# A change to a kernel

A Trainium2 kernel in Tile for eight cores. Each change is traced through the code before it is run; then its result is given, and at the end why.

## The inputs

From the reference program:

~~~python
D_MODEL = 2048
BATCH = 1
SEQ = 512
DEPTH = 1
CONV_WIDTH = D_MODEL // 2
ATTN_WIDTH = D_MODEL - CONV_WIDTH
DIFF_HEAD_DIM = 64
V_HEAD_DIM = 2 * DIFF_HEAD_DIM
N_DIFF_HEADS = ATTN_WIDTH // V_HEAD_DIM
CONV_KERNEL = 31
D_FF = -(-8 * D_MODEL // (3 * 256)) * 256
IN_WIDTH = 2 * CONV_WIDTH + 3 * ATTN_WIDTH
Q_BLOCK = 128
EPS = 1e-6
LN_EPS = 1e-5
kernel_name = "hymba_conformer_conv_diff_attn_swiglu"
_first_inputs = setup_float32
_narrow_inputs = setup_float32
~~~

The reference program's inputs, by name, type and shape, before any split over the cores:

~~~text
x: bfloat16 [1, 512, 2048]
norm1_g: bfloat16 [1, 2048]
w_in: bfloat16 [1, 2048, 5120]
conv_w: bfloat16 [1, 31, 1024]
conv_b: bfloat16 [1, 1024]
conv_ln_g: bfloat16 [1, 1024]
conv_ln_b: bfloat16 [1, 1024]
lam_q1: bfloat16 [1, 64]
lam_k1: bfloat16 [1, 64]
lam_q2: bfloat16 [1, 64]
lam_k2: bfloat16 [1, 64]
subln_g: bfloat16 [1, 128]
w_out: bfloat16 [1, 2048, 2048]
norm2_g: bfloat16 [1, 2048]
w_gate: bfloat16 [1, 2048, 5632]
w_up: bfloat16 [1, 2048, 5632]
w_down: bfloat16 [1, 5632, 2048]
final_g: bfloat16 [2048]
~~~

## The kernel

This version passes the check below.

~~~python
import numpy as np
import ml_dtypes
import concourse.bass as bass
import concourse.tile as tile
from concourse import mybir
BF = mybir.dt.bfloat16
F32 = mybir.dt.float32
AF = mybir.ActivationFunctionType
OP = mybir.AluOpType
AX = mybir.AxisListType
MESH = ("core_a", "core_b", "hbm")
GROUPS = [list(range(8))]
EPS = 1e-6
LN_EPS = 1e-5
def input_shard_spec():
    return {
        "conv_w": (None, None, MESH),
        "conv_b": (None, MESH),
        "conv_ln_g": (None, MESH),
        "conv_ln_b": (None, MESH),
        "norm2_g": (None, MESH),
        "w_out": (None, None, MESH),
        "w_gate": (None, None, MESH),
        "w_up": (None, None, MESH),
        "w_down": (None, MESH, None),
    }
def _constants():
    p = np.arange(128)
    ident = np.eye(128, dtype=np.float32)
    mask = np.where(p[None, :] <= p[:, None], 0.0, -1e30).astype(np.float32)
    sel = np.zeros((128, 8, 128), np.float32)
    for r in range(8):
        for t in range(16):
            for g in range(8):
                sel[16 * r + t, g, 8 * t + g] = 1.0
    rep = np.zeros((128, 128), np.float32)
    for g in range(8):
        rep[g, g::8] = 1.0
    grp = (p[:, None] // 8 == p[None, :] // 8).astype(np.float32)
    selb = np.zeros((128, 4, 128), np.float32)
    for i in range(4):
        selb[i, i] = 1.0
        selb[4 + i, i] = 1.0
    small = np.concatenate([ident, mask, rep, selb.reshape(128, 512)], 1).astype(ml_dtypes.bfloat16)
    return small, sel.reshape(128, 1024).astype(ml_dtypes.bfloat16), grp
def kernel(tc, ins, outs):
    nc = tc.nc
    V, A, PE, PO, SP = nc.vector, nc.scalar, nc.tensor, nc.gpsimd, nc.sync
    out = outs[0]
    c_small, c_sel, c_grp = _constants()
    d_small = nc.inline_tensor(c_small, name="c_small")
    d_sel = nc.inline_tensor(c_sel, name="c_sel")
    d_grp = nc.inline_tensor(c_grp, name="c_grp")
    with (
        tc.sbuf_pool(name="w", bufs=1) as wp,
        tc.sbuf_pool(name="o1", bufs=1) as o1,
        tc.sbuf_pool(name="o2", bufs=1) as o2,
        tc.sbuf_pool(name="o3", bufs=1) as o3,
        tc.sbuf_pool(name="o4", bufs=1) as o4,
        tc.sbuf_pool(name="o5", bufs=1) as o5,
        tc.sbuf_pool(name="s", bufs=1) as sp,
        tc.sbuf_pool(name="r", bufs=2) as rp,
        tc.psum_pool(name="acc", bufs=4) as pacc,
        tc.psum_pool(name="tp", bufs=2) as ptp,
        tc.psum_pool(name="sc", bufs=2) as psc,
    ):
        pid = SP.partition_id()
        pidv = V.partition_id()
        w_in = o2.tile([128, 16, 5, 128], BF, name="w_in", offset=0)
        w_out = wp.tile([128, 16, 256], BF, name="w_out")
        w_g = wp.tile([128, 16, 2, 704], BF, name="w_g")
        w_m = wp.tile([128, 16, 2, 64], BF, name="w_m")
        xt = o1.tile([128, 2, 2048], BF, name="xt", offset=0)
        xown = wp.tile([128, 4, 256], BF, name="xown")
        small = wp.tile([128, 3, 128], BF, name="small")
        selb = wp.tile([8, 4, 128], BF, name="selb")
        sel = wp.tile([128, 8, 128], BF, name="sel")
        grp = wp.tile([128, 128], F32, name="grp")
        vecs = wp.tile([6, 128], BF, name="vecs")
        vecw = wp.tile([31, 128], BF, name="vecw")
        vec1 = wp.tile([16, 128], BF, name="vec1")
        lamv = wp.tile([1, 4, 64], BF, name="lamv")
        fg8 = wp.tile([8, 256], BF, name="fg8")
        ident, maskt, rep = small[:, 0, :], small[:, 1, :], small[:, 2, :]
        x = ins["x"]
        win_v = ins["w_in"][0, :, :].rearrange("(t p) (j c) -> p t j c", p=128, j=5)
        A.dma_start(out=small[:, 0, :], in_=d_small[:, 0:128])
        A.dma_start(out=vec1[:], in_=ins["norm1_g"][:, :].flatten().rearrange("(a b) -> a b", b=128))
        A.dma_start(out=xt[:, 1, :], in_=x[0, 128:256, :])
        A.dma_start(out=vecw[:], in_=ins["conv_w"][0, :, :])
        for t in range(1):
            for c in range(2):
                SP.dma_start(out=xt[:, t, 1024 * c:1024 * c + 1024], in_=x[0, t * 128:(t + 1) * 128, 1024 * c:1024 * c + 1024])
        row = 0
        for nm, n, eng in (("norm2_g", 2, PO), ("conv_b", 1, PO), ("conv_ln_g", 1, PO), ("conv_ln_b", 1, PO), ("subln_g", 1, PO)):
            eng.dma_start(out=vecs[row:row + n, :], in_=ins[nm][:, :].flatten().rearrange("(a b) -> a b", b=128))
            row += n
        PO.dma_start(out=selb[:].rearrange("p a b -> p (a b)"), in_=d_small[0:8, 384:896])
        PO.dma_start(out=small[:, 1:3, :].rearrange("p a b -> p (a b)"), in_=d_small[:, 128:384])
        def load_in(js, n):
            for k in range(0, 16, n):
                for j in range(js.start, js.stop):
                    SP.dma_start(out=w_in[:, k:k + n, j, :], in_=win_v[:, k:k + n, j, bass.ds(pid * 128, 128)])
        xown_v = x[0, :, :].rearrange("(t p) c -> p t c", p=128)
        SP.dma_start(out=xown[:, 2:4, :], in_=xown_v[:, 2:4, bass.ds(pid * 256, 256)])
        load_in(slice(0, 2), 4)
        load_in(slice(2, 4), 4)
        for i, nm in enumerate(("lam_q1", "lam_k1", "lam_q2", "lam_k2")):
            SP.dma_start(out=lamv[:, i, :], in_=ins[nm][:, :])
        load_in(slice(4, 5), 4)
        def load_late():
            PO.memset(w_out[0:1, 0, 0:2], 0.0)
            SP.dma_start(out=w_out[:], in_=ins["w_out"][0, :, :].rearrange("(t p) c -> p t c", p=128))
            SP.dma_start(out=xown[:, 0:2, :], in_=xown_v[:, 0:2, bass.ds(pid * 256, 256)])
            SP.dma_start(out=fg8[:], in_=ins["final_g"][:].rearrange("(a b) -> a b", b=256))
            SP.dma_start(out=sel[:].rearrange("p a b -> p (a b)"), in_=d_sel[:, :])
            SP.dma_start(out=grp[:], in_=d_grp[:, :])
        def load_gu(q, js, gate=True):
            for j in js:
                nm = ("w_gate", "w_up")[j]
                if gate:
                    PO.memset(w_g[0:1, 4 * q, j, 0:2], 0.0)
                SP.dma_start(out=w_g[:, 4 * q:4 * q + 4, j, :],
                             in_=ins[nm][0, 512 * q:512 * q + 512, :].rearrange("(t p) c -> p t c", p=128))
        xT = o1.tile([128, 16, 256], BF, name="xT", offset=16384)
        xTb = o1.tile([128, 8, 2, 256], BF, name="xTb", offset=24576)
        xTv = [xT[:], xTb[:].rearrange("p a b c -> p (a b) c")]
        xTo = sp.tile([128, 2, 256], BF, name="xTo")
        ss_src = sp.tile([128, 2], F32, name="ss_src")
        ss_dst = sp.tile([128, 8, 2], F32, name="ss_dst")
        g1o = sp.tile([128, 2], F32, name="g1o")
        junko = sp.tile([128, 256], BF, name="junko")
        junk = o3.tile([128, 2048], BF, name="junk", offset=0)
        ssx = sp.tile([128, 4], F32, name="ssx")
        rsx = sp.tile([128, 4], F32, name="rsx")
        sv = sp.tile([128, 53], F32, name="sv")
        g1, g2, conv_b, ln_g, ln_b, subg, cw = (sv[:, 0:16], sv[:, 16:18], sv[:, 18:19], sv[:, 19:20],
                                                sv[:, 20:21], sv[:, 21:22], sv[:, 22:53])
        cwh = sp.tile([128, 31], F32, name="cwh")
        lnh = sp.tile([128, 2], F32, name="lnh")
        sub8 = sp.tile([128, 1], F32, name="sub8")
        diag = sp.tile([128, 31, 128], BF, name="diag")
        ones = sp.tile([128, 128], BF, name="ones")
        lams = sp.tile([128, 2], F32, name="lams")
        nlam = sp.tile([128, 1], F32, name="nlam")
        fg = sp.tile([128, 256], F32, name="fg")
        hpad = sp.tile([128, 542], BF, name="hpad")
        qT = sp.tile([128, 512], BF, name="qT")
        kT = sp.tile([128, 512], BF, name="kT")
        vt = sp.tile([128, 4, 128], BF, name="vt")
        H = range(2)
        mixT = [[o4.tile([128, 8, 256], BF, name=f"mixT{h}{i}", offset=8192 * h + 4096 * i) for i in range(2)] for h in H]
        hT = [o5.tile([128, 8, 2, 256], BF, name=f"hT{h}", offset=8192 * h) for h in H]
        st_src = [sp.tile([128, 4], F32, name=f"st_src{h}") for h in H]
        st_dst = [sp.tile([128, 8, 4], F32, name=f"st_dst{h}") for h in H]
        xs_src = [sp.tile([128, 2], F32, name=f"xs_src{h}") for h in H]
        xs_dst = [sp.tile([128, 8, 2], F32, name=f"xs_dst{h}") for h in H]
        avg = sp.tile([128, 2], BF, name="avg")
        mconv = [sp.tile([128, 256], BF, name=f"mconv{h}") for h in H]
        mattn = [sp.tile([128, 256], BF, name="mattn")] * 2
        hown = [sp.tile([128, 2, 256], BF, name=f"hown{h}") for h in H]
        fin_src = {}
        V.memset(ones[:], 1.0)
        V.memset(avg[:, 0:1], 1.0 / 1024)
        V.memset(avg[:, 1:2], 1.0 / 2048)
        V.memset(hpad[:, 0:30], 0.0)
        nhalf = sp.tile([128, 4], F32, name="nhalf")
        V.memset(nhalf[:], -0.5)
        def pw(o, i):
            PO.tensor_tensor(out=o, in0=i, in1=nhalf[:, 0:i.shape[1]], op=OP.pow)
        hl = sp.tile([128, 8], BF, name="hl")
        hlx = sp.tile([128, 8], BF, name="hlx")
        V.memset(hlx[:], 0.0)
        def tpf(name):
            return ptp.tile([128, 512], F32, name=name, tag="tp")
        def acc(name):
            return pacc.tile([128, 512], F32, name=name, tag="acc")
        def tps():
            return ptp.tile([128, 1024], BF, name="tpb", tag="tp")
        def scb(name):
            return psc.tile([128, 512], F32, name=name, tag="sc")
        def prep_g1():
            p = tps()
            PE.transpose(p[:, 0:16], vec1[:], ident[0:16, 0:16])
            V.tensor_copy(out=sv[:, 0:16], in_=p[:, 0:16])
        def prep_cw():
            p = tps()
            PE.transpose(p[:, 0:31], vecw[:], ident[0:31, 0:31])
            V.tensor_copy(out=sv[:, 22:53], in_=p[:, 0:31])
            V.tensor_scalar(out=cwh[:], in0=cw, scalar1=0.5, scalar2=None, op0=OP.mult)
        def prep_vec():
            p = tps()
            PE.transpose(p[:, 0:6], vecs[:], ident[0:6, 0:6])
            V.tensor_copy(out=sv[:, 16:22], in_=p[:, 0:6])
            V.tensor_scalar(out=lnh[:], in0=sv[:, 19:21], scalar1=0.5, scalar2=None, op0=OP.mult)
            V.tensor_scalar(out=sub8[:], in0=subg, scalar1=0.8, scalar2=None, op0=OP.mult)
        def prep_lam():
            pl = tpf("pl")
            PE.matmul(pl[:, 0:256], lhsT=ones[0:1, :], rhs=lamv[:].rearrange("p a b -> p (a b)"), start=True, stop=True)
            lsb = rp.tile([128, 4, 64], F32, name="lsb", tag="f32", bufs=6)
            V.tensor_copy(out=lsb[:].rearrange("p a b -> p (a b)"), in_=pl[:, 0:256])
            lamt = rp.tile([128, 4, 64], F32, name="lamt", tag="f32", bufs=6)[:, 0:2, :]
            for i in range(2):
                V.tensor_tensor(out=lamt[:, i, :], in0=lsb[:, 2 * i, :], in1=lsb[:, 2 * i + 1, :], op=OP.mult)
            V.reduce_sum(out=lams[:], in_=lamt, axis=AX.X)
            le = rp.tile([128, 2], F32, name="le")
            A.activation(out=le[:], in_=lams[:], func=AF.Exp)
            V.tensor_tensor(out=nlam[:], in0=le[:, 1:2], in1=le[:, 0:1], op=OP.subtract)
            V.tensor_scalar(out=nlam[:], in0=nlam[:], scalar1=-0.2, scalar2=None, op0=OP.add)
        def prep_fg():
            pf = tpf("pf")
            PE.matmul(pf[:, 0:256], lhsT=rep[0:8, :], rhs=fg8[:], start=True, stop=True)
            A.copy(out=fg[:], in_=pf[:, 0:256])
        def prep_diag(js, eng):
            for j in js:
                eng.tensor_scalar(out=diag[:, j, :], in0=ident, scalar1=cw[:, j:j + 1], scalar2=0.5, op0=OP.mult, op1=OP.mult)
        def hilo(v, n, hl):
            V.tensor_copy(out=hl[:, 0:n], in_=v)
            V.tensor_tensor(out=hl[:, 4:4 + n], in0=v, in1=hl[:, 0:n], op=OP.subtract)
        def hl_row(hl):
            p = tps()
            PE.transpose(p[0:8, 0:128], hl[:], ident)
            row = rp.tile([8, 128], BF, name="row")
            A.copy(out=row[:], in_=p[0:8, 0:128])
            return row
        def bcast(ps, row, n):
            for i in range(n):
                PE.matmul(ps[:, 128 * i:128 * i + 128], lhsT=selb[:, i, :], rhs=row[:], start=True, stop=True)
        def norm_x(t):
            A.activation(out=junk[:], in_=xt[:, t, :], func=AF.Square, accum_out=ssx[:, t:t + 1])
        def rs_x(h):
            v = rsx[:, 2 * h:2 * h + 2]
            if h == 1:
                V.reduce_sum(out=ssx[:, 2:4], in_=ss_dst[:].rearrange("p r f -> p f r"), axis=AX.X)
            V.tensor_scalar(out=v, in0=ssx[:, 2 * h:2 * h + 2], scalar1=1.0 / 2048, scalar2=EPS, op0=OP.mult, op1=OP.add)
            pw(v, v)
        def rs_xb(h):
            rs_xhl(h)
            rs_xrow()
        def rs_xhl(h):
            hilo(rsx[:, 2 * h:2 * h + 2], 2, hlx)
        def rs_xrow():
            lst["x"] = hl_row(hlx)
        def rs_x2(h):
            ps = tpf("prx")
            bcast(ps, lst["x"], 2)
            A.copy(out=rsb[:, 256 * h:256 * h + 256], in_=ps[:, 0:256])
        def xpose(t, hf):
            xpose_cp(t, hf, xpose_pe(t, hf))
        def xpose_pe(t, hf):
            p = pacc.tile([128, 1024], BF, name="xp", tag="acc")
            pv = p[:].rearrange("p (k t) -> p k t", k=8)
            for i in range(8):
                kt = 8 * hf + i
                PE.transpose(pv[:, i, :], xt[:, t, 128 * kt:128 * kt + 128], ident)
            return pv
        def xpose_cp(t, hf, pv):
            ks = slice(8 * hf, 8 * hf + 8)
            V.tensor_tensor(out=xT[:, ks, 128 * t:128 * t + 128], in0=pv,
                            in1=g1[:, ks].unsqueeze(2).to_broadcast([128, 8, 128]), op=OP.mult)
        def own_x():
            p = tps()
            for t in range(2):
                for ct in range(2):
                    PE.transpose(p[:, 256 * ct + 128 * t:256 * ct + 128 * t + 128], xown[:, 2 + t, 128 * ct:128 * ct + 128], ident)
            V.tensor_copy(out=g1o[:], in_=sv[:, bass.ds(pidv * 2, 2)])
            for ct in range(2):
                V.tensor_scalar(out=xTo[:, ct, :], in0=p[:, 256 * ct:256 * ct + 256], scalar1=g1o[:, ct:ct + 1], scalar2=None, op0=OP.mult)
            for t in range(2):
                A.activation(out=junko[:], in_=xown[:, 2 + t, :], func=AF.Square, accum_out=ss_src[:, t:t + 1])
        def own_send(cc, sem):
            inc = cc.remote_dma_broadcast_einops(xTb[:].rearrange("p a b c -> p a (b c)"), xTo[:].rearrange("p b c -> p (b c)"),
                                                 remote_sem=sem, repeat="R p f -> S p R f")
            inc += cc.remote_dma_broadcast_einops(ss_dst[:], ss_src[:], remote_sem=sem, repeat="R p f -> S p R f")
            cc.wait_inc(sem, inc, acquire=[xTb[:], ss_dst[:]])
        def in_mm(h, kt, js):
            for j in js:
                if j < 4:
                    bank, o = inp[h][j // 2], 256 * (j % 2)
                    PE.matmul(bank[:, o:o + 256], lhsT=w_in[:, kt, j, :], rhs=xTv[h][:, kt, :],
                              start=kt == 0 and j % 2 == 0, stop=kt == 15, skip_group_check=True)
                else:
                    for t in range(2):
                        ts = slice(128 * t, 128 * t + 128)
                        PE.matmul(inp[h][2][:, 128 * t:128 * t + 128], lhsT=xTv[h][:, kt, ts], rhs=w_in[:, kt, 4, :],
                                  start=kt == 0 and t == 0, stop=kt == 15, skip_group_check=True)
        def fin_ag(h):
            p = inp[h][0]
            hs = slice(256 * h, 256 * h + 256)
            gs = rp.tile([128, 256], F32, name="gs", tag="f32", bufs=6)
            V.tensor_tensor(out=gs[:], in0=p[:, 256:512], in1=rsb[:, hs], op=OP.mult)
            th = rp.tile([128, 256], F32, name="th", tag="f32", bufs=6)
            A.activation(out=th[:], in_=gs[:], func=AF.Tanh, scale=0.5)
            ar = rp.tile([128, 256], F32, name="ar", tag="f32", bufs=6)
            V.tensor_tensor(out=ar[:], in0=p[:, 0:256], in1=rsb[:, hs], op=OP.mult)
            V.scalar_tensor_tensor(out=hpad[:, 30 + 256 * h:286 + 256 * h], in0=th[:], scalar=1.0, in1=ar[:],
                                   op0=OP.add, op1=OP.mult)
        def fin_qk(h):
            hs = slice(256 * h, 256 * h + 256)
            for j, dst in enumerate((qT, kT)):
                V.tensor_tensor(out=dst[:, hs], in0=inp[h][1][:, 256 * j:256 * j + 256], in1=rsb[:, hs], op=OP.mult)
        def fin_v(h):
            for t in range(2):
                g = 2 * h + t
                A.activation(out=vt[:, g, :], in_=inp[h][2][:, 128 * t:128 * t + 128], func=AF.Copy, scale=rsx[:, g:g + 1])
        inp = {}
        cst = {}
        lst = {}
        NPE = (31, 21)
        side = {}
        def conv_dve(h, lo, hi):
            if lo == NPE[h]:
                side[h] = rp.tile([128, 256], F32, name="cd", bufs=1)
            cd = side[h]
            for j in range(lo, hi):
                src = hpad[:, j + 256 * h:j + 256 * h + 256]
                if j == NPE[h]:
                    V.tensor_scalar(out=cd[:], in0=src, scalar1=cwh[:, j:j + 1], scalar2=conv_b, op0=OP.mult, op1=OP.add)
                else:
                    V.scalar_tensor_tensor(out=cd[:], in0=src, scalar=cwh[:, j:j + 1], in1=cd[:], op0=OP.mult, op1=OP.add)
        def conv(h, lo, hi):
            if lo == 0:
                cst[h] = acc("pc")
            pc = cst[h]
            for j in range(lo, hi):
                PE.matmul(pc[:, 0:256], lhsT=diag[:, j, :], rhs=hpad[:, j + 256 * h:j + 256 * h + 256],
                          start=j == 0, stop=j == NPE[h] - 1)
        def conv_evac(h):
            pc = cst[h]
            c32 = rp.tile([128, 256], F32, name="c32", tag="f32", bufs=6)
            c16 = [rp.tile([128, 256], BF, name=f"c16{i}", bufs=1) for i in range(2)]
            if h in side:
                V.tensor_tensor(out=c32[:], in0=side[h][:], in1=pc[:, 0:256], op=OP.add)
                A.activation(out=c16[1][:], in_=c32[:], func=AF.Square)
                A.copy(out=c16[0][:], in_=c32[:])
            else:
                A.activation(out=c16[1][:], in_=pc[:, 0:256], func=AF.Square, bias=conv_b)
                A.activation(out=c16[0][:], in_=pc[:, 0:256], func=AF.Identity, bias=conv_b)
                A.activation(out=c32[:], in_=pc[:, 0:256], func=AF.Identity, bias=conv_b)
            cst[h] = (c32, c16, pc)
        def conv_stats(h, cc, sem):
            c32, c16, pc = cst[h]
            ps = tpf("pst")
            for i in range(2):
                for t in range(2):
                    PE.matmul(ps[:, 2 * i + t:2 * i + t + 1], lhsT=c16[i][:, 128 * t:128 * t + 128], rhs=avg[:, 0:1], start=True, stop=True)
            V.tensor_copy(out=st_src[h][:], in_=ps[:, 0:4])
            inc = cc.remote_dma_broadcast_einops(st_dst[h][:], st_src[h][:], remote_sem=sem, repeat="R p f -> S p R f")
            cc.wait_inc(sem, inc, acquire=[st_dst[h][:]])
        def conv_ln_a(h):
            tk = rp.tile([128, 4], F32, name="tk")
            m2 = rp.tile([128, 2], F32, name="m2")
            V.reduce_sum(out=tk[:], in_=st_dst[h][:].rearrange("p r f -> p f r"), axis=AX.X)
            V.tensor_tensor(out=m2[:], in0=tk[:, 0:2], in1=tk[:, 0:2], op=OP.mult)
            V.tensor_tensor(out=m2[:], in0=tk[:, 2:4], in1=m2[:], op=OP.subtract)
            V.tensor_scalar(out=m2[:], in0=m2[:], scalar1=0.0, scalar2=LN_EPS, op0=OP.max, op1=OP.add)
            pw(tk[:, 2:4], m2[:])
            lst[h] = tk
        def conv_ln_b(h):
            tk = lst[h]
            V.scalar_tensor_tensor(out=tk[:, 0:2], in0=tk[:, 0:2], scalar=-1.0, in1=tk[:, 2:4], op0=OP.mult, op1=OP.mult)
            hilo(tk[:], 4, hl)
        def conv_ln_t(h):
            lst["row"] = hl_row(hl)
        def conv_ln_c(h):
            c32, c16, pc = cst[h]
            ps = tpf("pst3")
            bcast(ps, lst["row"], 4)
            d = rp.tile([128, 256], F32, name="d", tag="f32", bufs=6)
            V.tensor_tensor(out=d[:], in0=ps[:, 256:512], in1=c32[:], op=OP.mult)
            V.tensor_tensor(out=d[:], in0=ps[:, 0:256], in1=d[:], op=OP.add)
            V.tensor_scalar(out=d[:], in0=d[:], scalar1=lnh[:, 0:1], scalar2=lnh[:, 1:2], op0=OP.mult, op1=OP.add)
            lst[h] = d
        def conv_ln_d(h, cc, sem):
            d = lst[h]
            t2 = rp.tile([128, 256], F32, name="t2", tag="f32", bufs=6)
            A.activation(out=t2[:], in_=d[:], func=AF.Tanh)
            V.scalar_tensor_tensor(out=mconv[h][:], in0=t2[:], scalar=1.0, in1=d[:], op0=OP.add, op1=OP.mult)
            inc = cc.remote_dma_broadcast_einops(mixT[h][0][:], mconv[h][:], remote_sem=sem, repeat="R p f -> S p R f")
            cc.wait_inc(sem, inc, acquire=[mixT[h][0][:]])
        ast = {}
        def scores(qt):
            scores_mm(qt)
            scores_sm(qt)
        def scores_mm(qt):
            n = 128 * (qt + 1)
            ps = [acc("s0"), acc("s1")] if qt != 2 else [scb("s0"), scb("s1")]
            for c in range(2):
                r = slice(64 * c, 64 * c + 64)
                PE.matmul(ps[c][:, 0:n], lhsT=qT[r, 128 * qt:128 * qt + 128], rhs=kT[r, 0:n], start=True, stop=False)
            for c in range(2):
                PE.matmul(ps[c][:, n - 128:n], lhsT=ident, rhs=maskt, start=False, stop=True)
            ast[qt] = ps
        def scores_sm(qt):
            ps = ast[qt]
            n = 128 * (qt + 1)
            mx = rp.tile([128, 2], F32, name="mx")
            pr = rp.tile([128, 2, 512], BF, name="pr")
            ssum = rp.tile([128, 2], F32, name="ssum")
            rc = rp.tile([128, 2], F32, name="rc")
            for c in range(2):
                V.reduce_max(out=mx[:, c:c + 1], in_=ps[c][:, 0:n], axis=AX.X)
            V.tensor_scalar(out=mx[:], in0=mx[:], scalar1=-0.125, scalar2=None, op0=OP.mult)
            for c in range(2):
                A.activation(out=pr[:, c, 0:n], in_=ps[c][:, 0:n], func=AF.Exp, bias=mx[:, c:c + 1], scale=0.125,
                             accum_out=ssum[:, c:c + 1])
            ast[qt] = (pr, rc, ssum)
        def probs(qt):
            n = 128 * (qt + 1)
            pr, rc, ssum = ast[qt]
            dgp = rp.tile([128, 128], BF, name="dgp")
            V.reciprocal(out=rc[:], in_=ssum[:])
            V.scalar_tensor_tensor(out=rc[:, 1:2], in0=rc[:, 1:2], scalar=ssum[:, 0:1], in1=nlam[:], op0=OP.mult, op1=OP.mult)
            V.tensor_scalar(out=dgp[:], in0=ident, scalar1=rc[:, 1:2], scalar2=None, op0=OP.mult)
            ast[qt] = (pr, rc, dgp)
        def pT(qt):
            pr, rc, dgp = ast[qt]
            n = qt + 1
            p = tpf("paT")
            for b in range(n):
                bs = slice(128 * b, 128 * b + 128)
                PE.matmul(p[:, bs], lhsT=pr[:, 0, bs], rhs=ident, start=True, stop=False)
                PE.matmul(p[:, bs], lhsT=pr[:, 1, bs], rhs=dgp[:], start=False, stop=True)
            aT = rp.tile([128, 4, 128], BF, name="aT")
            A.copy(out=aT[:, 0:n, :].rearrange("p a b -> p (a b)"), in_=p[:, 0:128 * n])
            ast[qt] = (aT, rc)
        def pv(qt):
            aT, rc = ast[qt]
            n = qt + 1
            if qt % 2 == 0:
                ast["po"] = scb("po")
            po = ast["po"][:, 128 * (qt % 2):128 * (qt % 2) + 128]
            for b in range(n):
                PE.matmul(po, lhsT=aT[:, b, :], rhs=vt[:, b, :], start=b == 0, stop=b == n - 1)
            if qt % 2 == 0:
                ast["so"] = rp.tile([128, 2], F32, name="so")
            so = ast["so"][:, qt % 2:qt % 2 + 1]
            jo = rp.tile([128, 128], BF, name="jo")
            on = rp.tile([128, 128], BF, name="on")
            A.activation(out=jo[:], in_=po, func=AF.Square, scale=rc[:, 0:1], accum_out=so)
            ast[qt] = (po, so, on, rc)
        def pv_rs(h):
            so = ast["so"]
            V.tensor_scalar(out=so[:], in0=so[:], scalar1=1.0 / 128, scalar2=EPS, op0=OP.mult, op1=OP.add)
            pw(so[:], so[:])
        def pvn(qt):
            po, so, on, rc = ast[qt]
            V.tensor_scalar(out=on[:], in0=po, scalar1=so, scalar2=rc[:, 0:1], op0=OP.mult, op1=OP.mult)
            ast[qt] = on
        def oT(qt):
            p = tps()
            PE.transpose(p[:, 0:128], ast[qt][:], ident)
            h, q = qt // 2, qt % 2
            V.tensor_scalar(out=mattn[h][:, 128 * q:128 * q + 128], in0=p[:, 0:128], scalar1=sub8[:], scalar2=None, op0=OP.mult)
        def attn_send(h, cc, sem):
            inc = cc.remote_dma_broadcast_einops(mixT[h][1][:], mattn[h][:], remote_sem=sem, repeat="R p f -> S p R f")
            cc.wait_inc(sem, inc, acquire=[mixT[h][1][:]])
        rst = {}
        xst = {}
        def out_proj(h, part, first):
            if first:
                rst[h] = [acc("pout"), acc("pout")]
            for ct in range(2):
                ps = rst[h][ct]
                if first:
                    for t in range(2):
                        PE.matmul(ps[:, 128 * t:128 * t + 128], lhsT=xown[:, 2 * h + t, 128 * ct:128 * ct + 128], rhs=ident,
                                  start=t == 0, stop=False, skip_group_check=True)
                for kt in range(8 * part, 8 * part + 8):
                    PE.matmul(ps[:, 0:256], lhsT=w_out[:, kt, 128 * ct:128 * ct + 128], rhs=mixT[h][part][:, kt - 8 * part, :],
                              start=False, stop=not first and kt % 8 == 7, skip_group_check=True)
        def x2_evac(h):
            pss = rst[h]
            x2 = rp.tile([128, 2, 256], BF, name="x2", bufs=1)
            sq = rp.tile([128, 2, 256], BF, name="sq", bufs=1)
            V.tensor_scalar(out=hown[h][:, 0, :], in0=pss[0][:, 0:256], scalar1=g2[:, 0:1], scalar2=None, op0=OP.mult)
            A.activation(out=hown[h][:, 1, :], in_=pss[1][:, 0:256], func=AF.Copy, scale=g2[:, 1:2])
            for ct in range(2):
                A.activation(out=sq[:, ct, :], in_=pss[ct][:, 0:256], func=AF.Square)
            for ct in range(2):
                V.tensor_copy(out=x2[:, ct, :], in_=pss[ct][:, 0:256])
            xst[h] = (x2, sq)
        def x2_send(h, cc, sem):
            xst["inc"] = cc.remote_dma_broadcast_einops(hT[h][:].rearrange("p a b c -> p a (b c)"),
                                                 hown[h][:].rearrange("p b c -> p (b c)"),
                                                 remote_sem=sem, repeat="R p f -> S p R f")
        def x2_stats(h, cc, sem):
            x2, sq = xst[h]
            inc = xst["inc"]
            ps = tpf("pxs")
            for t in range(2):
                for ct in range(2):
                    PE.matmul(ps[:, t:t + 1], lhsT=sq[:, ct, 128 * t:128 * t + 128], rhs=avg[:, 1:2], start=ct == 0, stop=ct == 1)
            A.copy(out=xs_src[h][:], in_=ps[:, 0:2])
            inc += cc.remote_dma_broadcast_einops(xs_dst[h][:], xs_src[h][:], remote_sem=sem, repeat="R p f -> S p R f")
            cc.wait_inc(sem, inc, acquire=[hT[h][:], xs_dst[h][:]])
        def x2_tok(h):
            x2, sq = xst[h]
            p = tps()
            for t in range(2):
                for ct in range(2):
                    PE.transpose(p[:, 256 * t + 128 * ct:256 * t + 128 * ct + 128], x2[:, ct, 128 * t:128 * t + 128], ident)
            V.tensor_copy(out=x2tok[:, 2 * h:2 * h + 2, :].rearrange("p a b -> p (a b)"), in_=p[:, 0:512])
        def x2_rs(h):
            tk = rp.tile([128, 2], F32, name="tkx")
            V.reduce_sum(out=tk[:], in_=xs_dst[h][:].rearrange("p r f -> p f r"), axis=AX.X)
            V.tensor_scalar(out=tk[:], in0=tk[:], scalar1=EPS, scalar2=None, op0=OP.add)
            pw(tk[:], tk[:])
            rst[h] = tk
        def x2_rs_b(h):
            x2_rs_hl(h)
            x2_rs_row()
        def x2_rs_hl(h):
            hilo(rst[h][:], 2, hlx)
        def x2_rs_row():
            xst["row"] = hl_row(hlx)
        def x2_rs_c(h):
            row = xst["row"]
            ps = tpf("pxr2")
            bcast(ps, row, 2)
            rs = rp.tile([128, 256], F32, name="rs")
            A.copy(out=rs[:], in_=ps[:, 0:256])
            rst[h] = rs
        gst = {}
        def gu(h, c):
            gu_mm(h, c)
            gu_ev(h, c)
        def gu_mm(h, c, js=H, ks=range(16)):
            hv = hT[h][:].rearrange("p a b c -> p (a b) c")
            if 0 in js and 0 in ks:
                gst[h, c] = acc("pgu")
            ps = gst[h, c]
            if c < 5:
                for j in js:
                    for kt in range(16):
                        PE.matmul(ps[:, 256 * j:256 * j + 256], lhsT=w_g[:, kt, j, 128 * c:128 * c + 128], rhs=hv[:, kt, :],
                                  start=kt == 0, stop=kt == 15)
            else:
                for kt in ks:
                    PE.matmul(ps[:, 0:256], lhsT=w_m[:, kt, :, :].rearrange("p a b -> p (a b)"), rhs=hv[:, kt, :], start=kt == 0, stop=kt == 15)
        def gu_t(t, c):
            h, o = t // 2, 128 * (t % 2)
            hv = hT[h][:].rearrange("p a b c -> p (a b) c")
            ps = acc("pgt")
            for j in range(2):
                for kt in range(16):
                    PE.matmul(ps[:, 128 * j:128 * j + 128], lhsT=w_g[:, kt, j, 128 * c:128 * c + 128], rhs=hv[:, kt, o:o + 128],
                              start=kt == 0, stop=kt == 15)
            rsl = rst[h][:, o:o + 128]
            gp, tg, up = (rp.tile([128, 256], F32, name=nm, tag="f32", bufs=6)[:, 0:128] for nm in ("gp", "tg", "up"))
            V.tensor_tensor(out=gp, in0=ps[:, 0:128], in1=rsl, op=OP.mult)
            A.activation(out=tg, in_=gp, func=AF.Tanh, scale=0.5)
            V.scalar_tensor_tensor(out=up, in0=ps[:, 128:256], scalar=0.5, in1=rsl, op0=OP.mult, op1=OP.mult)
            V.scalar_tensor_tensor(out=gp, in0=tg, scalar=1.0, in1=gp, op0=OP.add, op1=OP.mult)
            V.tensor_tensor(out=act[:, c, 128 * t:128 * t + 128], in0=gp, in1=up, op=OP.mult)
        def gu_ev(h, c):
            rs = rst[h]
            hs = slice(256 * h, 256 * h + 256)
            ps = gst[h, c]
            if c < 5:
                n, gsl, usl = 128, ps[:, 0:256], ps[:, 256:512]
                rsl = rs[:]
            else:
                n, gsl, usl = 64, ps[0:64, 0:256], ps[64:128, 0:256]
                rsl = rs[64:128, :]
            gp = rp.tile([128, 256], F32, name="gp", tag="f32", bufs=6)
            tg = rp.tile([128, 256], F32, name="tg", tag="f32", bufs=6)
            up = rp.tile([128, 256], F32, name="up", tag="f32", bufs=6)
            V.tensor_tensor(out=gp[0:n, :], in0=gsl, in1=rs[0:n, :], op=OP.mult)
            A.activation(out=tg[0:n, :], in_=gp[0:n, :], func=AF.Tanh, scale=0.5)
            if c < 5:
                V.scalar_tensor_tensor(out=up[:], in0=usl, scalar=0.5, in1=rsl, op0=OP.mult, op1=OP.mult)
            else:
                up2 = rp.tile([128, 256], F32, name="up2", bufs=1)
                V.scalar_tensor_tensor(out=up2[64:128, :], in0=usl, scalar=0.5, in1=rsl, op0=OP.mult, op1=OP.mult)
                A.copy(out=up[0:64, :], in_=up2[64:128, :])
            V.scalar_tensor_tensor(out=gp[0:n, :], in0=tg[0:n, :], scalar=1.0, in1=gp[0:n, :], op0=OP.add, op1=OP.mult)
            PO.tensor_tensor(out=act[0:n, c, hs], in0=gp[0:n, :], in1=up[0:n, :], op=OP.mult)
            if c == 5:
                A.copy(out=act[64:128, c, hs], in_=act[0:64, c, hs])
        def down(t, a, mid=None):
            ts = slice(128 * t, 128 * t + 128)
            pss = [acc("pd"), acc("pd")]
            last5 = t == 0 and a == 0
            def five():
                for b in range(2):
                    PE.matmul(pss[b][:], lhsT=act[64 * b:64 * b + 64, 5, ts], rhs=w_d5[64 * b:64 * b + 64, a, :],
                              start=not last5, stop=last5)
            if not last5:
                five()
            order = [(b, kt) for b in range(2) for kt in range(5)]
            if a == 0:
                order = [(b, kt) for b in range(2) for kt in range(4)] + [(0, 4), (1, 4)]
            for b, kt in order:
                q = 2 * a + b
                PE.matmul(pss[b][:], lhsT=act[:, kt, ts], rhs=w_d[:, kt, 512 * q:512 * q + 512],
                          start=last5 and kt == 0, stop=not last5 and kt == 4)
            if last5:
                five()
            for b in range(2):
                q = 2 * a + b
                o = part[t][:, 512 * q:512 * q + 512]
                if t == 3:
                    V.tensor_tensor(out=o, in0=pss[b][:], in1=zpad[:, 512 * q:512 * q + 512], op=OP.add)
                elif b == 0:
                    A.copy(out=o, in_=pss[b][:])
                else:
                    V.tensor_copy(out=o, in_=pss[b][:])
                if mid is not None and b == 0:
                    mid()
            if t < 3 and a == 1:
                dst = part[t][:, bass.ds(pidv * 256, 256)]
                V.tensor_tensor(out=dst, in0=dst, in1=x2tok[:, t, :], op=OP.add)
        def rs_send(t, cc, sem):
            inc = cc.remote_dma_broadcast_einops(rec[t][:], part[t][:], remote_sem=sem, rearrange="R (S t) (g c) -> S (t g) R c",
                                                 sizes=dict(g=8))
            cc.wait_inc(sem, inc, acquire=[rec[t][:]])
        NG = (6, 2)
        def rs_part(a, cc, sem):
            inc = cc.remote_dma_broadcast_einops(rech[a][:], part[3][:, 1536 * a:1536 * a + 256 * NG[a]], remote_sem=sem,
                                                 rearrange="R (S t) c -> S (R t) c")
            cc.wait_inc(sem, inc, acquire=[rech[a][:]])
        fst = {}
        def fin_tot(t):
            tot = rp.tile([128, 256], F32, name="tot")
            fst[t] = tot
            return tot
        def fin_sum(t, hs=H):
            tot = fst[t] if t in fst else fin_tot(t)
            for h in hs:
                cs = slice(128 * h, 128 * h + 128)
                V.reduce_sum(out=tot[:, cs], in_=rec[t][:, :, cs].rearrange("p r c -> p c r"), axis=AX.X)
        def fin_part(a):
            if a == 0:
                fst[3] = scb("pfin")
            for g in range(NG[a]):
                PE.matmul(fst[3][:, 0:256], lhsT=sel[:, 6 * a + g, :], rhs=rech[a][:, 256 * g:256 * g + 256],
                          start=a == 0 and g == 0, stop=a == 1 and g == 1)
        def fin_norm(t):
            fs = rp.tile([128, 1], F32, name="fs")
            fr = rp.tile([128, 1], F32, name="fr")
            fj = rp.tile([128, 256], BF, name="fj")
            src = fst[t][:, 0:256]
            A.activation(out=fj[:], in_=src, func=AF.Square, accum_out=fs[:])
            fst[t] = (src, fs, fr)
        def fin_scale(t):
            src, fs, fr = fst[t]
            p2 = scb("pfs")
            PE.matmul(p2[:, 0:1], lhsT=grp[:], rhs=fs[:], start=True, stop=True)
            V.tensor_scalar(out=fr[:], in0=p2[:, 0:1], scalar1=1.0 / 2048, scalar2=EPS, op0=OP.mult, op1=OP.add)
            pw(fr[:], fr[:])
            fin_src[t] = rp.tile([128, 256], BF, name="fin_src")
            V.scalar_tensor_tensor(out=fin_src[t][:], in0=src, scalar=fr[:], in1=fg[:], op0=OP.mult, op1=OP.mult)
        def fin_send(ts, cc, sem):
            inc = 0
            for t in ts:
                inc += cc.remote_dma_broadcast_einops(fin[t][:], fin_src[t][:], remote_sem=sem, repeat="R p f -> S p R f")
            cc.wait_inc(sem, inc, acquire=[fin[t][:] for t in ts])
            for t in ts:
                SP.dma_start(out=out[0, 128 * t:128 * t + 128, :].rearrange("(r t) (g c) -> (t g) r c", r=8, g=8), in_=fin[t][:])
        E = mybir.EngineType
        with tc.manual_schedule(engines={E.PE, E.DVE, E.Activation, E.Pool}):
            outs1 = [b[:] for h in H for b in (*mixT[h], hT[h], st_dst[h], xs_dst[h])] + [xTb[:], ss_dst[:]]
            with tc.collective(replica_groups=GROUPS, shared_outs=outs1, sems=9) as cc:
                S = cc.sems
                def dummies(n):
                    w = tpf("warm")
                    for _ in range(n):
                        PE.matmul(w[:, 0:128], lhsT=ones[:], rhs=ones[:], start=True, stop=True)
                dummies(24)
                xp = [xpose_pe(0, 0)]
                prep_g1()
                xp.append(xpose_pe(0, 1))
                xpose_cp(0, 0, xp[0])
                xpose_cp(0, 1, xp[1])
                prep_cw()
                norm_x(0)
                dummies(12)
                xpose(1, 0)
                xpose(1, 1)
                norm_x(1)
                dummies(16)
                rsb = o3.tile([128, 512], F32, name="rsb", offset=4096)
                inp1 = [scb("pvA"), acc("pagA"), acc("pqkA")]
                inp[0] = (inp1[1], inp1[2], inp1[0])
                ga, qk, vv = (0, 1), (2, 3), (4,)
                prep_diag(range(4), PO)
                rs_x(0)
                prep_diag(range(4, 16), PO)
                prep_diag(range(16, 20), V)
                for kt in range(16):
                    in_mm(0, kt, ga)
                    if kt == 9:
                        rs_xb(0)
                        prep_diag(range(20, 24), V)
                    if kt == 13:
                        rs_x2(0)
                        prep_vec()
                fin_ag(0)
                prep_diag(range(24, 31), V)
                for kt in range(6):
                    in_mm(0, kt, qk)
                conv(0, 0, 16)
                own_x()
                conv(0, 16, 20)
                prep_lam()
                conv(0, 20, 31)
                conv_evac(0)
                for kt in range(6, 10):
                    in_mm(0, kt, qk)
                conv_stats(0, cc, S[0])
                own_send(cc, S[8])
                load_late()
                inp1 = [scb("pagB"), None, None]
                inp[1] = inp1
                for kt in range(10, 16):
                    in_mm(0, kt, qk)
                conv_ln_a(0)
                fin_qk(0)
                for kt in range(7):
                    in_mm(0, kt, vv)
                scores_mm(0)
                scores_mm(1)
                scores_sm(0)
                conv_ln_b(0)
                for kt in range(7, 10):
                    in_mm(0, kt, vv)
                scores_sm(1)
                conv_ln_t(0)
                for kt in range(10, 16):
                    in_mm(0, kt, vv)
                probs(0)
                rs_x(1)
                for kt in range(2):
                    in_mm(1, kt, ga)
                pT(0)
                fin_v(0)
                probs(1)
                for kt in range(2, 4):
                    in_mm(1, kt, ga)
                pT(1)
                conv_ln_c(0)
                load_gu(0, [0])
                for kt in range(4, 6):
                    in_mm(1, kt, ga)
                pv(0)
                pv(1)
                rs_xhl(1)
                pv_rs(0)
                conv_ln_d(0, cc, S[1])
                for kt in range(6, 10):
                    in_mm(1, kt, ga)
                rs_xrow()
                for kt in range(10, 14):
                    in_mm(1, kt, ga)
                pvn(0)
                pvn(1)
                oT(0)
                oT(1)
                attn_send(0, cc, S[2])
                for q in range(1, 4):
                    load_gu(q, [0])
                for kt in range(14, 16):
                    in_mm(1, kt, ga)
                rs_x2(1)
                inp1[1] = acc("pqkB")
                fin_ag(1)
                conv_dve(1, 21, 25)
                for kt in range(5):
                    in_mm(1, kt, qk)
                out_proj(0, 0, True)
                out_proj(0, 1, False)
                x2_evac(0)
                x2_send(0, cc, S[3])
                for kt in range(5, 14):
                    in_mm(1, kt, qk)
                conv_dve(1, 25, 31)
                x2_stats(0, cc, S[3])
                for q in range(4):
                    load_gu(q, [1])
                for kt in range(14, 16):
                    in_mm(1, kt, (2, 3))
                fin_qk(1)
                inp1[2] = scb("pvB")
                for kt in range(16):
                    in_mm(1, kt, (4,))
                fin_v(1)
                act = o3.tile([128, 6, 512], BF, name="act", offset=0)
                x2tok = o3.tile([128, 4, 256], BF, name="x2tok", offset=6144)
                part = [o2.tile([128, 2048], BF, name=f"part{t}", offset=4096 * t) for t in range(4)]
                zpad = o2.tile([128, 2048], BF, name="zpad", offset=16384)
                w_d = o1.tile([128, 5, 2048], BF, name="w_d", offset=0)
                w_d5 = o1.tile([128, 2, 512], BF, name="w_d5", offset=20480)
                conv(1, 0, 6)
                x2_rs(0)
                scores(2)
                x2_rs_hl(0)
                conv(1, 6, 11)
                scores(3)
                conv(1, 11, 14)
                prep_fg()
                x2_rs_row()
                probs(2)
                conv(1, 14, 21)
                conv_evac(1)
                probs(3)
                gu_mm(0, 0, [0])
                x2_rs_c(0)
                pT(2)
                conv_stats(1, cc, S[4])
                gu_mm(0, 0, [1])
                pT(3)
                pv(2)
                conv_ln_a(1)
                gu_ev(0, 0)
                gu_mm(0, 1, [0])
                pv(3)
                conv_ln_b(1)
                pv_rs(1)
                conv_ln_t(1)
                gu_mm(0, 1, [1])
                conv_ln_c(1)
                pvn(2)
                pvn(3)
                gu_mm(0, 2, [0])
                oT(2)
                oT(3)
                attn_send(1, cc, S[6])
                conv_ln_d(1, cc, S[5])
                gu_ev(0, 1)
                gu_mm(0, 2, [1])
                PO.memset(w_d[0:1, 0:5, 0:2], 0.0)
                PO.memset(w_d5[0:1, 0, 0:2], 0.0)
                PO.memset(w_d5[64:65, 0, 0:2], 0.0)
                SP.dma_start(out=w_d[:, 0:3, :], in_=ins["w_down"][0, 0:384, :].rearrange("(t p) c -> p t c", p=128))
                SP.dma_start(out=w_d[:, 3:5, :], in_=ins["w_down"][0, 384:640, :].rearrange("(t p) c -> p t c", p=128))
                wd5 = ins["w_down"][0, 640:704, :].rearrange("p (a b c) -> b p a c", a=2, b=2)
                for b in range(2):
                    SP.dma_start(out=w_d5[64 * b:64 * b + 64, :, :], in_=wd5[b])
                x2_tok(0)
                V.memset(zpad[:], 0.0)
                gu_ev(0, 2)
                gu(0, 3)
                out_proj(1, 0, True)
                out_proj(1, 1, False)
                x2_evac(1)
                x2_send(1, cc, S[7])
                for q in range(4):
                    for j in range(2):
                        PO.tensor_copy(out=w_m[:, 4 * q:4 * q + 4, j, :], in_=w_g[:, 4 * q:4 * q + 4, j, 640:704])
                gu_mm(0, 4, [0])
                x2_stats(1, cc, S[7])
                x2_tok(1)
                gu_mm(0, 4, [1])
                x2_rs(1)
                gu_ev(0, 4)
                gu_mm(0, 5)
                x2_rs_hl(1)
                gu_mm(1, 5, ks=range(8))
                x2_rs_row()
                gu_ev(0, 5)
                V.tensor_copy(out=zpad[:, bass.ds(pidv * 256, 256)], in_=x2tok[:, 3, :])
            rec = [o4.tile([128, 8, 256], BF, name=f"rec{t}", offset=4096 * t) for t in range(3)]
            rech = [o4.tile([128, 256 * NG[a]], BF, name=f"rech{a}", offset=12288 + 3072 * a) for a in range(2)]
            fin = [o1.tile([128, 8, 256], BF, name=f"fin{t}", offset=24576 + 4096 * t) for t in range(2)]
            fin += [o5.tile([128, 8, 256], BF, name=f"fin{t}", offset=4096 * (t - 2)) for t in range(2, 4)]
            outs2 = [b[:] for b in rec + rech + fin]
            with tc.collective(replica_groups=GROUPS, shared_outs=outs2, sems=8) as cc:
                S = cc.sems
                gu_mm(1, 5, ks=range(8, 16))
                x2_rs_c(1)
                gu_ev(1, 5)
                down(0, 0)
                down(0, 1)
                rs_send(0, cc, S[0])
                down(1, 0)
                down(1, 1)
                rs_send(1, cc, S[1])
                fin_sum(0)
                fin_norm(0)
                gu(1, 0)
                fin_scale(0)
                gu_t(2, 1)
                fin_sum(1)
                fin_norm(1)
                gu_t(2, 2)
                gu_t(2, 3)
                fin_scale(1)
                fin_send([0, 1], cc, S[5])
                gu_t(2, 4)
                down(2, 0)
                down(2, 1)
                rs_send(2, cc, S[2])
                gu_t(3, 1)
                fin_sum(2)
                fin_norm(2)
                gu_t(3, 2)
                gu_t(3, 3)
                fin_scale(2)
                fin_send([2], cc, S[6])
                gu_t(3, 4)
                down(3, 0)
                down(3, 1, lambda: rs_part(0, cc, S[3]))
                rs_part(1, cc, S[4])
                fin_part(0)
                fin_part(1)
                fin_norm(3)
                fin_scale(3)
                fin_send([3], cc, S[7])
~~~

## The check

Each version is built for the chip and then run in the instruction-level simulator with its race detector on. The run must end, and the outputs must be finite and agree with the reference within bounds. A version can fail by a data race, a semaphore race, a deadlock, NaN or inf, wrong values, a read of memory that it has not written, or a refusal by the build. The simulator fills memory that was never written with NaN and refuses most reads of bytes that still belong to an earlier tile. Tile gives a tile its slot at its first write; tiles of one tag take their slots in the order in which the code first writes them, while other ready work may be reordered; a deadlock over slots is found when the kernel is built.

## Change 1, to the kernel above

~~~diff
--- before.py
+++ after.py
@@ -36,7 +36,7 @@
     rep = np.zeros((128, 128), np.float32)
     for g in range(8):
         rep[g, g::8] = 1.0
-    grp = (p[:, None] // 8 == p[None, :] // 8).astype(np.float32)
+    grp = (p[:, None] // 8 == p[None, :] // 8).astype(np.float32) / 2048
     selb = np.zeros((128, 4, 128), np.float32)
     for i in range(4):
         selb[i, i] = 1.0
@@ -112,6 +112,8 @@
             PO.memset(w_out[0:1, 0, 0:2], 0.0)
             SP.dma_start(out=w_out[:], in_=ins["w_out"][0, :, :].rearrange("(t p) c -> p t c", p=128))
             SP.dma_start(out=xown[:, 0:2, :], in_=xown_v[:, 0:2, bass.ds(pid * 256, 256)])
+            load_gu(0, [0], False)
+            load_gu(1, [0], False)
             SP.dma_start(out=fg8[:], in_=ins["final_g"][:].rearrange("(a b) -> a b", b=256))
             SP.dma_start(out=sel[:].rearrange("p a b -> p (a b)"), in_=d_sel[:, :])
             SP.dma_start(out=grp[:], in_=d_grp[:, :])
@@ -306,7 +308,7 @@
         inp = {}
         cst = {}
         lst = {}
-        NPE = (31, 21)
+        NPE = (31, 18)
         side = {}
         def conv_dve(h, lo, hi):
             if lo == NPE[h]:
@@ -638,26 +640,50 @@
                           start=a == 0 and g == 0, stop=a == 1 and g == 1)
         def fin_norm(t):
             fs = rp.tile([128, 1], F32, name="fs")
-            fr = rp.tile([128, 1], F32, name="fr")
             fj = rp.tile([128, 256], BF, name="fj")
             src = fst[t][:, 0:256]
             A.activation(out=fj[:], in_=src, func=AF.Square, accum_out=fs[:])
-            fst[t] = (src, fs, fr)
-        def fin_scale(t):
-            src, fs, fr = fst[t]
+            fst[t] = (src, fs)
+        def fin_rs(t):
+            src, fs = fst[t]
+            fr = rp.tile([128, 1], F32, name="fr")
             p2 = scb("pfs")
             PE.matmul(p2[:, 0:1], lhsT=grp[:], rhs=fs[:], start=True, stop=True)
-            V.tensor_scalar(out=fr[:], in0=p2[:, 0:1], scalar1=1.0 / 2048, scalar2=EPS, op0=OP.mult, op1=OP.add)
+            V.tensor_scalar(out=fr[:], in0=p2[:, 0:1], scalar1=EPS, scalar2=None, op0=OP.add)
             pw(fr[:], fr[:])
+            return fr
+        def fin_scale(t):
+            src, fs = fst[t]
+            fr = fin_rs(t)
             fin_src[t] = rp.tile([128, 256], BF, name="fin_src")
             V.scalar_tensor_tensor(out=fin_src[t][:], in0=src, scalar=fr[:], in1=fg[:], op0=OP.mult, op1=OP.mult)
+        def fin_out(t, a, b):
+            SP.dma_start(out=out[0, 128 * t:128 * t + 128, :].rearrange("(r t) (g c) -> (t g) r c", r=8, g=8)[:, a:b, :],
+                         in_=fin[t][:, a:b, :])
         def fin_send(ts, cc, sem):
             inc = 0
             for t in ts:
                 inc += cc.remote_dma_broadcast_einops(fin[t][:], fin_src[t][:], remote_sem=sem, repeat="R p f -> S p R f")
             cc.wait_inc(sem, inc, acquire=[fin[t][:] for t in ts])
             for t in ts:
-                SP.dma_start(out=out[0, 128 * t:128 * t + 128, :].rearrange("(r t) (g c) -> (t g) r c", r=8, g=8), in_=fin[t][:])
+                fin_out(t, 0, 8)
+        def fin_late(t, cc, sy, sr):
+            src = fst[t][:, 0:256]
+            y = rp.tile([128, 256], BF, name="fin_src")
+            V.tensor_tensor(out=y[:], in0=src, in1=fg[:], op=OP.mult)
+            inc = cc.remote_dma_broadcast_einops(yall[:], y[:], remote_sem=sy, repeat="R p f -> S p R f")
+            cc.wait_inc(sy, inc, acquire=[yall[:]])
+            fin_norm(t)
+            fr = fin_rs(t)
+            inc = cc.remote_dma_broadcast_einops(frall[:], fr[:], remote_sem=sr, repeat="R p f -> S p R f")
+            cc.wait_inc(sr, inc, acquire=[frall[:]])
+            for h in range(2):
+                for r in range(4 * h, 4 * h + 4):
+                    if r % 4 == 3:
+                        A.activation(out=fin[t][:, r, :], in_=yall[:, r, :], func=AF.Copy, scale=frall[:, r, :])
+                    else:
+                        V.tensor_scalar(out=fin[t][:, r, :], in0=yall[:, r, :], scalar1=frall[:, r, :], scalar2=None, op0=OP.mult)
+                fin_out(t, 4 * h, 4 * h + 4)
         E = mybir.EngineType
         with tc.manual_schedule(engines={E.PE, E.DVE, E.Activation, E.Pool}):
             outs1 = [b[:] for h in H for b in (*mixT[h], hT[h], st_dst[h], xs_dst[h])] + [xTb[:], ss_dst[:]]
@@ -740,7 +766,6 @@
                     in_mm(1, kt, ga)
                 pT(1)
                 conv_ln_c(0)
-                load_gu(0, [0])
                 for kt in range(4, 6):
                     in_mm(1, kt, ga)
                 pv(0)
@@ -758,14 +783,14 @@
                 oT(0)
                 oT(1)
                 attn_send(0, cc, S[2])
-                for q in range(1, 4):
+                for q in range(2, 4):
                     load_gu(q, [0])
                 for kt in range(14, 16):
                     in_mm(1, kt, ga)
                 rs_x2(1)
                 inp1[1] = acc("pqkB")
                 fin_ag(1)
-                conv_dve(1, 21, 25)
+                conv_dve(1, 18, 25)
                 for kt in range(5):
                     in_mm(1, kt, qk)
                 out_proj(0, 0, True)
@@ -801,7 +826,7 @@
                 prep_fg()
                 x2_rs_row()
                 probs(2)
-                conv(1, 14, 21)
+                conv(1, 14, 18)
                 conv_evac(1)
                 probs(3)
                 gu_mm(0, 0, [0])
@@ -863,9 +888,11 @@
             rec = [o4.tile([128, 8, 256], BF, name=f"rec{t}", offset=4096 * t) for t in range(3)]
             rech = [o4.tile([128, 256 * NG[a]], BF, name=f"rech{a}", offset=12288 + 3072 * a) for a in range(2)]
             fin = [o1.tile([128, 8, 256], BF, name=f"fin{t}", offset=24576 + 4096 * t) for t in range(2)]
-            fin += [o5.tile([128, 8, 256], BF, name=f"fin{t}", offset=4096 * (t - 2)) for t in range(2, 4)]
-            outs2 = [b[:] for b in rec + rech + fin]
-            with tc.collective(replica_groups=GROUPS, shared_outs=outs2, sems=8) as cc:
+            fin += [o5.tile([128, 8, 256], BF, name=f"fin{t}", offset=8192 * (t - 2)) for t in range(2, 4)]
+            yall = o5.tile([128, 8, 256], BF, name="yall", offset=4096)
+            frall = sp.tile([128, 8, 1], F32, name="frall")
+            outs2 = [b[:] for b in rec + rech + fin[0:3] + [yall, frall]]
+            with tc.collective(replica_groups=GROUPS, shared_outs=outs2, sems=9) as cc:
                 S = cc.sems
                 gu_mm(1, 5, ks=range(8, 16))
                 x2_rs_c(1)
@@ -904,6 +931,4 @@
                 rs_part(1, cc, S[4])
                 fin_part(0)
                 fin_part(1)
-                fin_norm(3)
-                fin_scale(3)
-                fin_send([3], cc, S[7])
+                fin_late(3, cc, S[7], S[8])
~~~

### Trace

1. Hunks in order.
   - `grp` is divided by 2048.
   - `load_late` gains `load_gu(0, [0], False)` and `load_gu(1, [0], False)`, ungated DMA writes of `w_g`.
   - `NPE` becomes `(31, 18)`, touching `cd`, `diag` and bank `pc`.
   - `fin_norm` and `fin_scale` are split. `fin_rs` allocates `fr` and uses `pfs` (tag sc).
   - `fin_out` takes a slice of r. `fin_late` is new, using `y` (tag fin_src), `yall`, `frall`, S[7] and S[8].
   - `load_gu(0, [0])` is removed, and the later loop becomes `range(2, 4)`.
   - `conv_dve(1, 18, 25)` and `conv(1, 14, 18)` replace the old bounds.
   - `fin3` moves to o5 offset 8192, `yall` sits at 4096, and `frall` joins sp. `outs2` drops `fin[3]` and `sems` becomes 9.
   - The tail becomes `fin_late(3, cc, S[7], S[8])`.

2. Scale. `grp` entries become 1/2048, an exact power of two, and a float32 array divided by a Python int stays float32, matching the F32 tile. The matmul gives sum/2048. `fin_rs` then does `scalar1=EPS, scalar2=None, op0=OP.add`, so `fr` = mean + EPS, then pow -0.5. `grp` has no reader other than `fin_rs`. The value is unchanged.

3. Weight coverage. For j=0, `load_late` loads q=0 (kt 0..3) and q=1 (kt 4..7), and `range(2, 4)` loads kt 8..15. For j=1, `for q in range(4)` remains. All 16 kt are written once by DMA.
   - Is `load_gu` bound when `load_late` runs? It is defined after `load_late` but before the first call.
   - Does dropping the gate lose an ordering? The gate `PO.memset(w_g[0:1, 4 * q, j, 0:2], 0.0)` writes bytes that the DMA overwrites. `w_g` is a bufs=1 wp tile with no earlier occupant, so an early DMA has nothing to overtake. The readers in `gu_mm` and the `w_m` copy depend on the written slices.

4. Convolution split.
   - `conv_dve(1, 18, 25)`: at lo=18, equal to NPE[1], `cd` is created. j=18 writes it with `conv_b`, and j=19..24 add. The second call, 25..30, has lo≠18 and adds on.
   - On PE, conv(1) runs 0..5, 6..10, 11..13 and 14..17. start is at j=0 and stop at j == 17, the last trip.
   - Taps 0..17 and 18..30 make 31, each counted once.
   - `hpad` for j=30 reads 286:542, written by `fin_ag(1)` just before, and columns from 274 up for j=18 come from `fin_ag(0)`.
   - `conv_evac(1)` finds `1 in side` and adds `pc`, with the bias once. Half 0 keeps 31 on PE.

5. Tuple handling. For t=0..2, `fin_norm` sets `(src, fs)`, and `fin_rs` and `fin_scale` unpack two items. For t=3, `fin_late` takes `fst[3][:, 0:256]` while it is still the PSUM tile. `fin_norm(3)` slices the same tile and only then stores the tuple, and `fin_rs(3)` unpacks it. No slicing of a tuple occurs.

6. PSUM and operands in `fin_late`.
   - `V.tensor_tensor(out=y[:], in0=src, in1=fg[:], ...)` has one PSUM input and one SBUF input. The Trainium skill's PSUM page forbids two PSUM tensor inputs on VectorE, and here there is only one.
   - `fin_norm(3)` then has ScalarE read the same bank. Could the two reads collide? They are accesses by two engines to one tensor's bank, which Tile serializes.
   - Tag sc order is pfs(0), pfs(1), pfs(2), pfin, pfs(3) over 2 slots. pfs(3) takes the slot of pfs(2), whose reader, the `fr` add, was issued in `fin_scale(2)`. pfin stays in its own slot and no later sc tile is needed.

7. Slots in rp. fin_src writes go t=0, t=1, t=2, y over two slots. `y` takes the slot of t=1, whose only reader is the broadcast in `fin_send([0, 1])`, issued far earlier. `fr` order is 0, 1, 2, 3, so fr(3) follows fr(1), whose reader is the scale in `fin_scale(1)`. Now fr(3) is read by a remote DMA and nothing overwrites it afterwards. `fs` and `fj` keep their order.

8. Overlap in o5. hT0 covers 0..8191 and hT1 covers 8192..16383.
   - fin2 is 0..4095, yall 4096..8191, fin3 8192..12287, mutually disjoint.
   - yall is written by other cores, so hT0 must be dead here before the second collective. `gu(0, 3)`, `gu_mm(0, 4, ...)` and `gu_mm(0, 5)` are the last h=0 uses, all in the first collective. In the second, `gu_mm(1, 5)`, `gu(1, 0)` and `gu_t(2..3, c)` have h=1. Nothing there reads hT0.
   - fin3 lies in hT1, still read by `gu_t(3, 4)` inside the second collective. Would a peer write it early? No: `fin[0:3]` keeps it out of `outs2`, and its only writers are the local activation and tensor_scalar in `fin_late`. The slot is taken at the first write, after hT1's last reader, so the PE reads order before it. The issue order PE `gu_t(3, 4)`, then `down(3, ...)`, then `fin_late` contains no cycle.

9. Semaphores. `sems=9` gives S[0..8]. Uses are 0, 1, 2 (rec), 3, 4 (rech), 5, 6 (fin), 7 (y), 8 (fr), one wait each. Could y increments meet the fr wait? They have separate semaphores, so the partial-count hazard on the Trainium skill's DMA page for transfers sharing one semaphore does not arise. Could the cores block one another? Each core issues the y broadcast before `cc.wait_inc(sy, ...)`, and y depends only on the rech parts. The fr broadcast follows and needs only y already sent by all. There is no cycle, even if the wait holds an issuing engine.

10. Indices and values. `yall` [128, 8, 256] receives core R's `src*fg` at [:, R, :]. `frall` [128, 8, 1] receives core R's [128, 1] under the same `R p f -> S p R f`, here with f=1 (4 bytes, an aligned F32). h=0: r=0,1,2 on VectorE, r=3 on ScalarE, then `fin_out(3, 0, 4)`. h=1: r=4,5,6, then 7, then `fin_out(3, 4, 8)`. Every r is written before its DMA, and the two DRAM slices are disjoint row groups. `frall[:, r, :]` is a [128, 1] fp32 scalar, legal for both engines. y is rounded to bf16 before scaling, one extra rounding of relative size about 2^-9.

11. Space. `frall` adds 32 bytes per partition before padding, and the o5 extent stays at 16384. Growth is negligible. The body of the einops helper is not printed, so its treatment of f=1 cannot be read. `xs_dst` with f=2 has the same form, and no printed rule separates the two.

12. Weighing. No fault was found. The riskiest new access is the remote write of `yall` over hT0, closed by `gu_mm(0, 5)` being hT0's last use before the second collective. Next comes the local write of fin3 over hT1, closed by `fin[0:3]` in `outs2` and the first-write slot rule. The forecast is that the version will pass, with residual doubt over the unseen helper at f=1.

Verdict before the run: it passes the check (chance of passing: 85 in 100).

### Result

The version passed the check.

## Why change 1 passed

A near version deadlocked:

~~~text
concourse.bass_interp.DeadlockException: Deadlock detected!
Tile yall_1406 (needed by I-1408, InstRemoteDMABroadcastHostgenTriggerAnt from kernel.py::895) is waiting for a slot of tag 'offset=8192 bytes=4096 bufs=1 align_bytes=32' of pool 'o5' (bufs=1); live tiles on the bytes of that tag's free slots: hT1_212.
Tile pd_1485 (needed by I-1487, InstMatmult from kernel.py::589) is waiting for a slot of tag 'acc' of pool 'acc' (bufs=4); all of that tag's slots are held by pd_1434, pd_1450, pd_1469, pd_1470.
If the tiles on a line above must be live at the same time, raise bufs= for their tag or give some of them another tag.
[cut]
~~~

From that version to this one:

~~~diff
--- before.py
+++ after.py
@@ -889,6 +889,6 @@
             rech = [o4.tile([128, 256 * NG[a]], BF, name=f"rech{a}", offset=12288 + 3072 * a) for a in range(2)]
             fin = [o1.tile([128, 8, 256], BF, name=f"fin{t}", offset=24576 + 4096 * t) for t in range(2)]
-            fin += [o5.tile([128, 8, 256], BF, name=f"fin{t}", offset=4096 * (t - 2)) for t in range(2, 4)]
-            yall = o5.tile([128, 8, 256], BF, name="yall", offset=8192)
+            fin += [o5.tile([128, 8, 256], BF, name=f"fin{t}", offset=8192 * (t - 2)) for t in range(2, 4)]
+            yall = o5.tile([128, 8, 256], BF, name="yall", offset=4096)
             frall = sp.tile([128, 8, 1], F32, name="frall")
             outs2 = [b[:] for b in rec + rech + fin[0:3] + [yall, frall]]
~~~

The change could most easily have broken where a buffer that peers write takes over hidden-state bytes in pool `o5`. `yall` is listed in `outs2`, a shared output of the second collective.

The near version had `offset=8192` for `yall`, the bytes of `hT1`. Its message says that `yall_1406`, needed by a remote-DMA trigger instruction, waits for that slot while `hT1_212` is live. By the printed hunk's numbering the message's source line is the second `with tc.collective(...)`. But `hT1` is still read inside that collective, by `gu_mm(1, 5, ks=range(8, 16))`, `gu(1, 0)` and the `gu_t` calls. Entry therefore waits for work that, likely, stands behind the entry; the message is cut, and its `acc` line is likely a consequence.

Here `offset=4096` puts `yall` on `hT0`, whose last reader is `gu_mm(0, 5)` in the first collective. `fin3` goes to 8192, over `hT1`, but `fin[0:3]` leaves it out of `outs2`, so it needs its slot only at its local writes in `fin_late`, after `gu_t(3, 4)`.

That a shared output needs its slot at the collective's entry comes from the message; slots at first write is the given rule of Tile.

The trace in hindsight. Step 8 decided it: it found `hT0` dead before the second collective and `fin3` outside `outs2`.

Step 4 is false in "columns from 274 up for j=18 come from `fin_ag(0)`": that tap reads 274 to 529, and `fin_ag(0)` writes only up to 285, so 286 to 529 come from `fin_ag(1)`.

Step 9 is false in "needs only y already sent by all": `fr` is made from `fs` and `grp` and never reads `y`. Its conclusion stands, since `cc.wait_inc` by default holds no engine.

Step 11 left the helper at f=1 open because its body is not printed; the pass settles that for the simulator, and a chip run is not run.

To carry over. When a buffer listed in a collective's `shared_outs` is laid over an older tile's bytes, check that the older tile's last reader comes before that collective. A tile written only locally, and left out of the list, may reuse bytes that are still read inside it, if its first write comes after the last of those reads.
